# A change to a kernel

A Trainium2 kernel in Tile for eight cores. Each change is traced through the code before it is run; then its result is given, and at the end why.

## The inputs

From the reference program:

~~~python
D_MODEL = 1024
BATCH = 1
SEQ = 1024
DEPTH = 1
GRID_W = 64
CTX_LEN = 256
NA_HEADS = 8
NA_DH = 64
NA_W = NA_HEADS * NA_DH
NA_KH = 8
NA_KW = 16
GDN_HEADS = 4
GDN_DK = 128
GDN_DV = 128
GDN_W = GDN_HEADS * GDN_DV
GDN_QKV_W = 2 * GDN_HEADS * GDN_DK + GDN_W
GDN_CHUNK = 64
CONV_K = 5
ROPE_AXIS_DIM = GDN_DK // 2
ROPE_BASE = 10000.0
EPS = 1e-6
MIX_W = NA_W + GDN_W
IN_WIDTHS = (NA_W, NA_W, NA_W, NA_W, GDN_QKV_W, GDN_W, 2 * GDN_HEADS, 2 * GDN_HEADS)
IN_DIM = sum(IN_WIDTHS)
IN_SPLITS = tuple(int(s) for s in np.cumsum(IN_WIDTHS)[:-1])
kernel_name = 'hybrid_natten_gdn_diffusion_block'
_drawn_inputs = setup_float32
def setup_float32(seed: int = 0) -> dict:
    key = jax.random.key(0)
    ks = jax.random.split(key, 16)
    f32 = jnp.float32
    nrm = lambda kk, shape, s: jax.random.normal(kk, shape, f32) * s
    x = nrm(ks[0], (BATCH, SEQ, D_MODEL), 1.0)
    c = nrm(ks[1], (BATCH, D_MODEL), 1.0)
    ctx = nrm(ks[2], (BATCH, CTX_LEN, D_MODEL), 1.0)
    c_ctx = nrm(ks[3], (D_MODEL,), 1.0)
    w_ada = nrm(ks[4], (DEPTH, D_MODEL, 3 * D_MODEL), 0.5 * D_MODEL ** -0.5)
    b_ada = nrm(ks[5], (DEPTH, 3 * D_MODEL), 0.01)
    g_pre = 1.0 + nrm(ks[6], (DEPTH, D_MODEL), 0.02)
    g_post = 1.0 + nrm(ks[7], (DEPTH, D_MODEL), 0.02)
    w_in = nrm(ks[8], (DEPTH, D_MODEL, IN_DIM), D_MODEL ** -0.5)
    conv_w = nrm(ks[9], (DEPTH, CONV_K, GDN_QKV_W), CONV_K ** -0.5)
    rpb = nrm(ks[10], (DEPTH, NA_HEADS, 2 * NA_KH - 1, 2 * NA_KW - 1), 0.1)
    A_log = jnp.log(jax.random.uniform(ks[11], (DEPTH, 2, GDN_HEADS), f32, 1.0, 16.0))
    dt = jnp.exp(jax.random.uniform(ks[12], (DEPTH, 2, GDN_HEADS), f32,
                                    math.log(1e-3), math.log(1e-1)))
    dt_bias = dt + jnp.log(-jnp.expm1(-dt))
    gdn_norm_w = 1.0 + nrm(ks[13], (DEPTH, GDN_DV), 0.02)
    w_out = nrm(ks[14], (DEPTH, MIX_W, D_MODEL), MIX_W ** -0.5)
    return {'x': x, 'c': c, 'ctx': ctx, 'c_ctx': c_ctx, 'w_ada': w_ada, 'b_ada': b_ada,
            'g_pre': g_pre, 'g_post': g_post, 'w_in': w_in, 'conv_w': conv_w, 'rpb': rpb,
            'A_log': A_log, 'dt_bias': dt_bias, 'gdn_norm_w': gdn_norm_w, 'w_out': w_out}
def setup_float32(seed=0):
    import zlib
    import numpy as np
    out = dict(_drawn_inputs(seed))
    spreads = {}
    factors = {'b_ada': 4.821, 'g_pre': 6.551, 'g_post': 8.0, 'rpb': 8.0, 'gdn_norm_w': 8.0}
    for name, (base, spread) in spreads.items():
        noise = np.random.default_rng([zlib.crc32(name.encode()), seed]).standard_normal(out[name].shape)
        drawn = base * np.exp(spread * noise) if base else spread * noise
        out[name] = jnp.asarray(drawn.astype(out[name].dtype))
    for name, factor in factors.items():
        out[name] = (out[name] * factor).astype(out[name].dtype)
    return out
def setup_inputs():
    return {k: jnp.asarray(v).astype(jnp.bfloat16) for k, v in setup_float32(0).items()}
~~~

## The kernel

This version passes the check below. Parts that the changes do not touch are left out, as marked.

~~~python
import numpy as np
import ml_dtypes
from concourse import mybir
import concourse.bass as bass
from concourse.libnrt import get_dma_mask_from_physical, logical_to_physical_core_id
from concourse.kernels.custom_comms.mesh import (
    tile_mesh_allgather_device,
    tile_mesh_alltoall_device,
)
AF = mybir.ActivationFunctionType
ALU = mybir.AluOpType
AX = mybir.AxisListType
BF = mybir.dt.bfloat16
HF = mybir.dt.float16
F32 = mybir.dt.float32
NEG = -1.0e30
G8 = [list(range(8))]
KSET = [(0, 4), (0, 4), (0, 5), (1, 6), (2, 7), (3, 8), (4, 8), (4, 8)]
LEVELS = [1, 2, 4, 8, 16, 32, 64]
def input_shard_spec():
    a8 = ("core_a", "core_b", "hbm")
    return {"w_ada": (None, None, a8), "x": (None, a8, None), "ctx": (None, a8, None)}
def _bf(a):
    return np.ascontiguousarray(np.asarray(a, np.float32).astype(ml_dtypes.bfloat16))
def _hf(a):
    return np.ascontiguousarray(np.asarray(a, np.float32).astype(np.float16))
def _mkap(ap, dims):
    from concourse.ap import AP
    return AP(tensor=ap.tensor, offset=ap.offset, ap=dims)
def _peers(arm):
    base = arm.logical - arm.logical % 8
    def to(r):
        ph = logical_to_physical_core_id(base + r, arm.node_id_4)
        return ph % 8, get_dma_mask_from_physical(int(arm) % 128, ph)
    return arm.logical % 8, to
def _arrivals(arm):
    base = arm.logical - arm.logical % 8
    me = int(arm) % 128
    return sum(bin(get_dma_mask_from_physical(logical_to_physical_core_id(base + q, arm.node_id_4), me)).count("1") for q in range(8))
def _tables():
    t = {}
    eye = np.eye(128, dtype=np.float32)
    rev = eye[::-1].copy()
    dirc = np.zeros((2, 128, 2), np.float32)
    dirc[0, :, 1] = 1
# ... lines 46 to 53 left out
    C = np.concatenate([np.cos(ar), np.cos(ar), np.cos(ac), np.cos(ac)], 1)
    S = np.concatenate([-np.sin(ar), np.sin(ar), -np.sin(ac), np.sin(ac)], 1)
# ... lines 56 to 91 left out
def kernel(tc, ins, outs):
    nc = tc.nc
    out = outs[0]
    T = _tables()
    D = {k: nc.inline_tensor(v, name="tb_" + k) for k, v in T.items()}
    sy = nc.sync
    from contextlib import ExitStack
    with ExitStack() as es:
# ... lines 100 to 102 left out
        dp = es.enter_context(tc.tile_pool(name="dp", bufs=1, space=bass.MemoryType.DRAM))
        tmp = es.enter_context(tc.sbuf_pool(name="tmp", bufs=1))
        def bank(dt=F32, name="b"):
            return ps.tile([128, 512 if dt == F32 else 1024], dt, name=name, tag="b")
        def t_(shape, dt=HF, name=None, tag=None):
            return sb.tile(shape, dt, name=name, tag=tag or name)
# ... lines 109 to 138 left out
        pid_v = nc.vector.partition_id()
        dr_v = nc.vector.snap(pid_v % 2)
        pid_a = nc.scalar.partition_id()
        dr_a = nc.scalar.snap(pid_a % 2)
        pid_p = nc.gpsimd.partition_id()
        dr_p = nc.gpsimd.snap(pid_p % 2)
        pid_t = nc.tensor.partition_id()
        dr_t = nc.tensor.snap(pid_t % 2)
        hd_v = nc.vector.snap(pid_v // 2)
        bcol = nc.vector.snap(dr_v * 4 + pid_v // 2)
        wv = ins["w_in"][0].rearrange("(k p) n -> p k n", p=128)
        wg = t_([128, 8, 3, 128], BF, name="wg")
        alog = t_([128, 2], BF, name="alog")
        def ldg(s):
            sy.dma_start(out=wg[:, :, s, :], in_=wv[:, :, bass.ds(hd * 128 + (2048 + 512 * s), 128)])
        ldg(1)
        ldg(0)
# ... lines 156 to 158 left out
        nc.vector.memset(nhalf[:], -0.5)
        nc.vector.memset(ss[:, bass.ds(dr_v, 1)], 1.0)
        nc.vector.memset(ss[:, bass.ds(hd_v, 1)], 1.0)
        gg2 = t_([128, 42], F32, name="gg2")
        nc.vector.memset(gg2[:], 0.0)
# ... lines 164 to 172 left out
        scr = dp.tile([1, 640], BF, name="scr")
# ... lines 174 to 176 left out
        def warm(n, rhs):
            wm = bank(F32, "wm")
            w = rhs.shape[-1]
            for _ in range(n):
                last = nc.tensor.matmul(wm[:, 0:w], identb, rhs, start=True, stop=True)
            return last
# ... lines 183 to 187 left out
        def pt_(shape, name, dt=F32):
            return sb.tile(shape, dt, name=name)
        junk = tmp.tile([128, 1024], BF, name="junk", tag="junk", bufs=2)
        junk2 = tmp.tile([128, 1024], BF, name="junkb", tag="junk", bufs=2)
# ... lines 192 to 196 left out
        def rstd(r_, c_, n_):
            nc.vector.tensor_tensor(out=r_[:], in0=ss[0:n_, c_:c_ + 1], in1=ss[0:n_, c_ + 1:c_ + 2], op=ALU.add)
            nc.vector.tensor_scalar(out=r_[:], in0=r_[:], scalar1=1.0 / 1024, scalar2=1e-6, op0=ALU.mult, op1=ALU.add)
            return nc.gpsimd.tensor_tensor(out=r_[:], in0=r_[:], in1=nhalf[0:n_, 0:1], op=ALU.pow)
# ... lines 201 to 207 left out
        wm0 = bank(F32, "wm")
        nc.tensor.matmul(wm0[:, 0:128], identb, cb[:, bass.ds(dr_t * 128, 128)], start=True, stop=True)
        warm(2, cb[:])
        pX = [ps2.tile([128, 1024], F32, name=f"pX{i}", tag="na") for i in range(2)]
        def px_(k):
            return pX[k // 2 % 2][:, (k // 4 * 2 + k % 2) * 128:(k // 4 * 2 + k % 2) * 128 + 128]
# ... lines 214 to 220 left out
        for h in range(4):
            hv = pX[h % 2][:, h // 2 * 256:h // 2 * 256 + 256].rearrange("p (a b) -> p a b", a=2)
            hsl[h] = (nc.vector.tensor_copy if h % 2 else nc.scalar.copy)(out=hs[h][:], in_=hv)
        def send_h(cc, h):
            return cc.remote_dma_broadcast_einops(hT[h][:].rearrange("p r k c -> p r (k c)"), hs[h][:].rearrange("p k c -> p (k c)"),
                                                  remote_sem=cc.sems[h], repeat="R p f -> S p R f")
# ... lines 227 to 253 left out
        wtm = t_([128, 8, 208], BF, name="wtm")
        sy.dma_start(out=alog[:, 0:1], in_=ins["A_log"][0].rearrange("d h -> (d h)")[bass.ds(dr * 4 + hd, 1)].partition_broadcast(128))
        sy.dma_start(out=alog[:, 1:2], in_=ins["dt_bias"][0].rearrange("d h -> (d h)")[bass.ds(dr * 4 + hd, 1)].partition_broadcast(128))
        perm = t_([128, 128], name="perm")
        sy.dma_start(out=perm[:], in_=D["perm"][bass.ds(dr, 1)].rearrange("o p n -> (o p) n"))
        dirf = t_([128, 130], F32, name="dirf")
        sy.dma_start(out=dirf[:], in_=D["dirf"][bass.ds(dr, 1)].rearrange("o p n -> (o p) n"))
        permf = dirf[:, 0:128]
        with tc.issue_after(mpl.ins):
# ... lines 263 to 271 left out
        with tc.issue_after(msi.ins):
            cw = t_([128, 15], F32, name="cw")
            nc.vector.tensor_copy(out=cw[:].rearrange("p (s t o) -> p s t o", s=3, o=1), in_=cwp[:, 0:60].rearrange("p (t s h) -> p s t h", s=3, h=4)[:, :, :, bass.ds(hd_v, 1)])
            gps_ = pt_([128, 8], "gps_")
            nc.vector.tensor_copy(out=gps_[:], in_=gpp[:, 0:8])
# ... lines 277 to 289 left out
        nc.vector.tensor_tensor(out=madd[:], in0=mall[:].rearrange("p r (j v) -> p (r j) v", v=2),
                                in1=pvs[:, 16:40].unsqueeze(2).to_broadcast([128, 24, 2]), op=ALU.add)
        Gm = t_([128, 8, 2], F32, name="Gm")
        nc.vector.scalar_tensor_tensor(out=Gm[:], in0=madd[:, 8:16, :], scalar=1.0, in1=pvs[:, 40:48].unsqueeze(2).to_broadcast([128, 8, 2]),
                                       op0=ALU.add, op1=ALU.mult)
        shb = t_([128, 8], name="shb")
        nc.vector.tensor_copy(out=shb[:], in_=madd[:, 0:8, 0])
        wgs = t_([128, 8, 3, 128], name="wgs")
        def scaled(dst, src, k, eng):
            if eng == "v":
                return nc.vector.tensor_scalar(out=dst, in0=src, scalar1=Gm[:, k, 0:1], scalar2=None, op0=ALU.mult)
            if eng == "p":
                return nc.gpsimd.tensor_scalar(out=dst, in0=src, scalar1=Gm[:, k, 0:1], scalar2=None, op0=ALU.mult)
            return nc.scalar.activation(out=dst, in_=src, func=AF.Identity, scale=Gm[:, k, 0:1])
# ... lines 304 to 322 left out
        gnw = t_([128, 128], BF, name="gnw")
        wout = t_([128, 8, 1024], BF, name="wout")
        with tc.issue_after(trig.ins):
            nc.gpsimd.memset(ch[0:1, 0:1], 0.0)
            nc.gpsimd.memset(wtm[0:1, :, 192:193], 0.0)
            for w_ in (ropet, wtm, wqk, tri, gnw, wout, nmask, sel):
                nc.gpsimd.memset(w_[(slice(0, 1),) + (slice(None),) + (slice(0, 1),) * (len(w_.shape) - 2)], 0.0)
            nc.gpsimd.dma_start(out=scr[:, :], in_=zpad[:])
        sy.dma_start(out=ch[:], in_=D["ch"][:, :])
        rope = ropet[:].rearrange("p (t a c) -> p t a c", t=2, a=4)
        sy.dma_start(out=ropet[:], in_=D["rope"][bass.ds(dr, 1)].rearrange("o p n -> (o p) n"))
        sy.dma_start(out=wtm[:, :, 192:208], in_=wv[:, :, 4096:4112])
        sy.dma_start(out=wtm[:, :, 0:64], in_=wv[:, :, bass.ds(pid * 64 + 1024, 64)])
        sy.dma_start(out=wtm[:, :, 64:128], in_=wv[:, :, bass.ds(pid * 64 + 1536, 64)])
        sy.dma_start(out=wtm[:, :, 128:192], in_=wv[:, :, bass.ds(pid * 64 + 3584, 64)])
        sy.dma_start(out=wqk[:, :, 0:64], in_=wv[:, :, bass.ds(pid * 64, 64)])
        sy.dma_start(out=wqk[:, :, 64:128], in_=wv[:, :, bass.ds(pid * 64 + 512, 64)])
        sy.dma_start(out=tri[:], in_=D["tri"][:, :])
        sy.dma_start(out=gnw[:], in_=ins["gdn_norm_w"][0].partition_broadcast(128))
        rp = t_([15, 2, 31], BF, name="rp")
        sy.dma_start(out=rp[:, 0, :], in_=ins["rpb"][0, bass.ds(pid, 1)].rearrange("o a b -> (o a) b"))
        rv = rp[:, 0, 30:31]
        def rev_rp(aft):
            with tc.issue_after(aft.ins):
                nc.gpsimd.tensor_copy(out=rp[:, 1, :], in_=_mkap(rv, [list(rv.ap[0]), [-1, 31]]))
# ... lines 348 to 369 left out
        DT = [t_([128, 5, 128], name=f"DT{g}") for g in range(2)]
        lm5 = t_([128, 7, 5, 64], name="lm5")
        offd = t_([128, 128], name="offd")
        AU = [t_([128, 5, 128], name=f"AU{g}") for g in range(2)]
        def inits(aft):
            with tc.issue_after(aft.ins):
                for g in range(2):
                    nc.gpsimd.tensor_copy(out=Dm[g][:], in_=ident.unsqueeze(1).to_broadcast([128, 5, 128]))
                    nc.gpsimd.tensor_copy(out=DT[g][:], in_=ident.unsqueeze(1).to_broadcast([128, 5, 128]))
                for g in range(2):
                    pass
                nc.gpsimd.tensor_scalar(out=offd[:], in0=ident, scalar1=-1.0, scalar2=1.0, op0=ALU.mult, op1=ALU.add)
                for l in range(7):
                    nc.gpsimd.tensor_copy(out=lm5[:, l], in_=lmask[:, l:l + 1, :].to_broadcast([128, 5, 64]))
        O = t_([128, 14, 128], name="O")
        R = t_([128, 14, 128], name="R")
        OFF = (0, 4, 9)
        def chunk(s, n, d):
            if n < 2:
                return (O, R)[n][:, OFF[s] + 4, :]
            a = (n - 2) % 4
            return (O if n < 6 else R)[:, bass.ds(d * (3 - 2 * a) + a + OFF[s], 1), :].rearrange("p a b -> p (a b)")
        def QN(n, d):
            return chunk(0, n, d)
        ec = [0]
        def evac(out, in_):
            if ec[0] % 2 == 0:
                nc.scalar.copy(out=out, in_=in_)
            else:
                nc.vector.tensor_copy(out=out, in_=in_)
            ec[0] += 1
        def hx(k, lo, n):
            return hT[k // 2][:, lo:lo + n, k % 2, :]
        pbs = pt_([128, 3, 4], "pbs")
        def shift_rows(dst, w_, n):
            for k in range(8):
                nc.tensor.matmul(dst, w_(k), shb[:, k:k + 1].to_broadcast([128, n]), start=k == 0, stop=k == 7)
        def proj_own():
            pb = bank(F32, "pb")
            pj = {s: bank(F32, f"pj{s}") for s in (1, 0, 2)}
            for s in range(2):
                shift_rows(pb[:, 4 * s:4 * s + 4], lambda k: wg[:, k, s, :], 4)
            warm(2, cb[:])
            pjl = [None]
            def pj_(k, sl):
                for s in sl:
                    pjl[0] = nc.tensor.matmul(pj[s][:].rearrange("p (a b) -> p a b", b=128), wgs[:, k, s, :], hT[k // 2][:, bass.ds(dr_t * 4, 4), k % 2, :], start=k == 0, stop=k == 7)
            for k in range(2):
                pj_(k, (1, 0))
            with tc.issue_after(pjl[0].ins):
                shift_rows(pb[:, 8:12], lambda k: wg[:, k, 2, :], 4)
            for k in range(2):
                pj_(k, (2,))
# ... lines 423 to 426 left out
            for s in (1, 0, 2):
                if s:
                    nc.scalar.activation(out=rawx[:, s, 2:514], in_=pj[s][:], func=AF.Identity, bias=pbs[:, s, 0:1])
                else:
                    nc.vector.tensor_scalar(out=rawx[:, s, 2:514], in0=pj[s][:], scalar1=pbs[:, s, 0:1], scalar2=None, op0=ALU.add)
            return pjl[0]
        rawc = t_([128, 2, 132], name="rawc")
        def proj_c():
            pj = bank(F32, "pj")
            for s in (1, 2):
                for k in range(8):
                    nc.tensor.matmul(pj[:, (s - 1) * 132:s * 132], wg[:, k, s, :], hc[:, k, bass.ds(dr_t * 128, 132)], start=k == 0, stop=k == 7)
            return nc.vector.tensor_copy(out=rawc[:], in_=pj[:, 0:264].rearrange("p (s c) -> p s c", s=2))
        def conv(s):
            pc = bank(F32, "pc")
            for a in (1, 2, 0, 3):
                for tap in range(5):
                    nc.tensor.matmul(pc[:, a * 128:(a + 1) * 128], rawx[:, s, a * 128 + tap:a * 128 + tap + 128], wd[:, s * 5 + tap, :], start=tap == 0, stop=tap == 4)
            nc.scalar.activation(out=O[:, OFF[s]:OFF[s] + 4, :], in_=pc[:].rearrange("p (a b) -> p a b", b=128), func=AF.Silu)
        def conv_c():
            pc = bank(F32, "pcc")
            for s in (1, 2):
                for tap in range(5):
                    nc.tensor.matmul(pc[:, (s - 1) * 128:s * 128], rawc[:, s - 1, tap:tap + 128], wd[:, s * 5 + tap, :], start=tap == 0, stop=tap == 4)
            return nc.scalar.activation(out=O[:, 8:14:5, :], in_=pc[:, 0:256].rearrange("p (a b) -> p a b", b=128), func=AF.Silu)
        Bq = t_([128, 12, 128], BF, name="Bq")
        def Bn(h):
            d0, n = ((0, 4), (4, 3), (1, 5))[h]
            v = Brev[:, 2 * d0, 63:64]
            return _mkap(v, [list(v.ap[0]), [128, n], [64, 2], [-1, 64]])
        zs = t_([128, 8, 128], name="zs")
        def tokproj(n):
            pz = bank(F32, "pz")
            w = 64 if n < 2 else 192
            pzv = pz[:, 0:2 * w].rearrange("p (a c) -> p a c", a=2)
            for a in range(2):
                for k in range(8):
                    h = hc[:, k, a * 128 + 2:a * 128 + 130] if n < 2 else hT[k // 2][:, n + a - 2, k % 2, :]
                    nc.tensor.matmul(pz[:, a * w:(a + 1) * w], h, wtm[:, k, 0:w], start=k == 0, stop=k == 7)
            if n >= 2:
                zt = tmp.tile([128, 2, 128], F32, name="zt", tag="zt", bufs=1)
# ... lines 468 to 470 left out
        def baproj():
            wba = t_([128, 8, 2], name="wba")
            for c in range(2):
              with tc.issue_after(rwi.ins):
                nc.vector.tensor_copy(out=wba[:, :, c:c + 1], in_=wtm[:, :, bass.ds(bcol + (192 + 8 * c), 1)])
            yield
            pb = bank(F32, "pba")
            def part(lo, hi):
                for n in range(lo, hi):
                    for k in range(8):
                        h = hc[:, k, 128 * n + 2:128 * n + 130] if n < 2 else hT[k // 2][:, n - 2, k % 2, :]
                        nc.tensor.matmul(pb[:, 2 * n:2 * n + 2], h, wba[:, k, :], start=k == 0, stop=k == 7)
            part(0, 5)
# ... lines 484 to 495 left out
        def sumsq(src, dst, n, mul):
            for a in range(n):
                jk = tmp.tile([128, 128], HF, name="jk", tag="jk", bufs=2)
                nc.scalar.activation(out=jk[:], in_=src[:, a, :], func=AF.Square, accum_out=dst[:, a:a + 1])
            nc.vector.tensor_scalar(out=dst[:, 0:n], in0=dst[:, 0:n], scalar1=mul, scalar2=mul * 1e-6, op0=ALU.mult, op1=ALU.add)
            return nc.gpsimd.tensor_tensor(out=dst[:, 0:n], in0=dst[:, 0:n], in1=nhalf[:, 0:n], op=ALU.pow)
        def l2n(src, dst, n):
            for a in range(n):
                li = nc.vector.tensor_scalar(out=src[:, a, :], in0=src[:, a, :], scalar1=dst[:, a:a + 1], scalar2=None, op0=ALU.mult)
            return li
        def do_rope(xv):
            r1_ = tmp.tile([128, 4, 128], HF, name="r1_", tag="r1_", bufs=2)
            r2_ = tmp.tile([128, 4, 128], HF, name="r2_", tag="r2_", bufs=2)
            nc.vector.tensor_tensor(out=r1_[:], in0=xv, in1=rope[:, 0, :, :], op=ALU.mult)
            xw = xv.rearrange("p a (x h d) -> p (a x) h d", x=2, h=2)
            sw = rope[:, 1, :, :].rearrange("p a (x h d) -> p (a x) h d", x=2, h=2)
            rw = r2_[:].rearrange("p a (x h d) -> p (a x) h d", x=2, h=2)
            for h in range(2):
                nc.vector.tensor_tensor(out=rw[:, :, h, :], in0=xw[:, :, 1 - h, :], in1=sw[:, :, h, :], op=ALU.mult)
            nc.vector.tensor_tensor(out=xv, in0=r1_[:], in1=r2_[:], op=ALU.add)
# ... lines 516 to 519 left out
        def na_proj(g, part=None):
            n = 512 if g < 2 else 256
            if part != 1:
                npj[g] = bank(F32, "pj")
            pj = npj[g]
            for k in range(8) if part is None else range(4 * part, 4 * part + 4):
                if g < 2:
                    napl[0] = nc.tensor.matmul(pj[:].rearrange("p (a b) -> p a b", b=128), wqk[:, k, :], hx(k, 4 * g, 4), start=k == 0, stop=k == 7)
                else:
                    nc.tensor.matmul(pj[:, 0:256], wqk[:, k, :], hc[:, k, 2:258], start=k == 0, stop=k == 7)
            if part == 0:
                return
            if g < 2:
                nc.scalar.mul(out=qa[:, g * 512:g * 512 + n], in_=pj[0:64, 0:n], mul=-0.125)
            nc.vector.tensor_copy(out=ka[:, g * 512:g * 512 + n], in_=pj[64:128, 0:n])
# ... lines 535 to 550 left out
        for k in range(8):
# ... lines 552 to 556 left out
            elif e == "p":
                hkp = nc.gpsimd.tensor_scalar(out=hk, in0=hk, scalar1=Gm[:, k, 0:1], scalar2=madd[:, k, 0:1], op0=ALU.mult, op1=ALU.add)
            else:
                nc.scalar.activation(out=hk, in_=hk, func=AF.Identity, scale=Gm[:, k, 0:1], bias=madd[:, k, 0:1])
        rev_rp(hkp)
        sy.dma_start(out=scr[0, 48:48 + 465].rearrange("(a b) -> a b", b=31), in_=rp[:, 1, :])
        for a2 in range(2):
            src = _mkap(scr[0, 31 * (1 - a2):31 * (1 - a2) + 1], [[1, 64], [31, 14], [1, 64]])
            sy.dma_start(out=Brev[a2 * 64:(a2 + 1) * 64, :, :], in_=src)
        sy.dma_start(out=wout[:], in_=ins["w_out"][0].rearrange("(k p) n -> p k n", p=128))
        kqT = t_([128, 10, 2, 128], name="kqT", tag="wgs")
        kvp = t_([128, 10, 2, 128], name="kvp")
        kp, vp = kvp[:, :, 0, :], kvp[:, :, 1, :]
        def pqpp(lo, aft=None, cp=None):
            pq = bank(F32, "pq")
            w = 2 if lo else 1
            for n in (lo, lo + 1):
                c = (n - lo) * w * 128
# ... lines 575 to 577 left out
            def ev():
                (nc.scalar.copy if lo >= 6 else nc.vector.tensor_copy)(out=kqT[:, lo:lo + 2, 0:w, :], in_=pq[:, 0:w * 256].rearrange("p (a w b) -> p a w b", a=2, w=w))
            if aft is not None:
                with tc.issue_after(aft.ins):
                    ev()
            else:
                ev()
            pp_ = bank(F32, "pp")
            for n in (lo, lo + 1):
                c = (n - lo) * 256
                nc.tensor.matmul(pp_[:, c:c + 128], perm[:], chunk(1, n, dr_t), start=True, stop=True)
                nc.tensor.matmul(pp_[:, c + 128:c + 256], perm[:], chunk(2, n, dr_t), start=True, stop=True)
            (cp or nc.scalar.copy)(out=kvp[:, lo:lo + 2], in_=pp_[:].rearrange("p (a w b) -> p a w b", a=2, w=2))
        bap = baproj()
        next(bap)
# ... lines 593 to 615 left out
        def xmi(g, ls):
            for l in ls:
                xl = nc.gpsimd.tensor_copy(out=Xm[g][:, l], in_=ident.unsqueeze(1).to_broadcast([128, 5, 128]))
            return xl
        with tc.issue_after(ptrig.ins):
# ... lines 621 to 645 left out
        AQ = t_([128, 10, 2, 128], name="AQ", tag="AQ")
        dec = t_([128, 10, 128], name="dec", tag="xx0")
        def mk_AQ(n):
            pk = bank(F32, "pkk")
            w = 2 if n >= 2 else 1
            nc.tensor.matmul(pk[:, 0:w * 128], kqT[:, n, 0, :], kqT[:, n, 0:w, :].rearrange("p a b -> p (a b)"), start=True, stop=True)
            nc.vector.scalar_tensor_tensor(out=AQ[:, n, 0:w, :], in0=pk[:, 0:w * 128].rearrange("p (a b) -> p a b", b=128), scalar=beta[:, n:n + 1],
                                           in1=dec[:, n:n + 1, :].to_broadcast([128, w, 128]), op0=ALU.mult, op1=ALU.mult)
# ... lines 654 to 660 left out
        gz = t_([128, 4, 128], name="gz")
        agi = t_([128, 8, 128], name="agi", tag="agi")
        nm = pt_([128, 8], "nm")
        nmc = pt_([128, 8], "nmc")
        rcp = pt_([128, 8], "rcp")
        sums = pt_([128, 8], "sums")
        def na_geo(i):
            j0, j1 = KSET[i]
            nk = j1 - j0
            b0 = (j0 - i + 3) if i in (0, 1, 6, 7) else 7 + (j0 - i + 2)
            return j0, nk, b0, nk * 128 + 256
        Ps, PTs = {}, {}
        def na_S(i):
            j0, nk, b0, W = na_geo(i)
            pS = ps2.tile([128, 1024], F32, name="pSc", tag="na")
            qi = qa[:, i * 128:(i + 1) * 128]
            with tc.issue_after(nas[0].ins):
                nc.tensor.matmul(pS[:, nk * 128:W], qi, ka[:, 1024:1280], start=True, stop=True)
            nc.tensor.matmul(pS[:, 0:512], qi, ka[:, j0 * 128:j0 * 128 + 512], start=True, stop=True)
            if nk == 5:
                nc.tensor.matmul(pS[:, 512:640], qi, ka[:, j0 * 128 + 512:j0 * 128 + 640], start=True, stop=True)
            nc.vector.tensor_reduce(out=nmc[:, i:i + 1], in_=pS[:, nk * 128:W], axis=AX.X, op=ALU.min)
            nc.vector.tensor_tensor_reduce(out=pS[:, 0:nk * 128], in0=pS[:, 0:nk * 128], in1=Bq[:, b0:b0 + nk, :].rearrange("p a b -> p (a b)"),
                                           scale=1.0, scalar=nmc[:, i:i + 1], op0=ALU.add, op1=ALU.min, accum_out=nm[:, i:i + 1])
            P = tmp.tile([128, 896], HF, name="P", tag="P", bufs=2)
            nc.scalar.activation(out=P[:, 0:W], in_=pS[:, 0:W], func=AF.Exp, scale=-1.0, bias=nm[:, i:i + 1], accum_out=sums[:, i:i + 1])
            Ps[i] = P
        def na_T(i):
            j0, nk, b0, W = na_geo(i)
            pT = bank(HF, "pTt")
            for a in range(nk + 2):
                nc.tensor.transpose(pT[:, a * 128:(a + 1) * 128], Ps[i][:, a * 128:(a + 1) * 128], ident)
            PT = tmp.tile([128, 896], HF, name="PT", tag="PT", bufs=2)
            nc.scalar.copy(out=PT[:, 0:W], in_=pT[:, 0:W])
            PTs[i] = PT
        def na_O(i):
            j0, nk, b0, W = na_geo(i)
            PT = PTs[i]
            pO = bank(F32, "pO")
            vch = [j0 + a + 2 for a in range(nk)] + [0, 1]
            for a, vc in enumerate(vch):
                nc.tensor.matmul(pO[:, 0:64], PT[:, a * 128:(a + 1) * 128], Vaug[:, vc, :], start=a == 0, stop=a == nk + 1)
            nc.vector.reciprocal(out=rcp[:, i:i + 1], in_=sums[:, i:i + 1])
            nc.vector.scalar_tensor_tensor(out=ani[:, i:i + 1, 0:64], in0=pO[:, 0:64].unsqueeze(1), scalar=rcp[:, i:i + 1], in1=zs[:, i:i + 1, 0:64], op0=ALU.mult, op1=ALU.mult)
        def half(ap, b, par):
            return ap.rearrange("p (n t b) -> p t n b", t=2, b=b)[:, par]
        def halves(ap, b, par):
            return ap.rearrange("p a (n t b) -> p t (a n) b", t=2, b=b)[:, par]
        xml = [None]
        def unit(g):
            eng = nc.gpsimd if g else nc.vector
            with ExitStack() as e2:
                if not g:
                    e2.enter_context(tc.issue_after(xml[0].ins))
                eng.tensor_tensor(out=AU[g][:], in0=AQ[:, g * 5:g * 5 + 5, 0, :], in1=offd[:].unsqueeze(1).to_broadcast([128, 5, 128]), op=ALU.mult)
                return eng.tensor_tensor(out=AU[g][:], in0=AU[g][:], in1=ident.unsqueeze(1).to_broadcast([128, 5, 128]), op=ALU.add)
        def inv_X(l, b, g):
            px = bank(F32, "px")
            for a in range(5):
                nas[0] = nc.tensor.matmul(px[:, a * 64:(a + 1) * 64].rearrange("p (n b) -> p n b", b=b), AU[g][:, a, :] if l else AQ[:, g * 5 + a, 0, :], half(Dm[g][:, a, :], b, 0), start=True, stop=True)
            xml[0] = nc.vector.tensor_tensor(out=halves(Xm[g][:, l], b, 0), in0=px[:, 0:320].rearrange("p (n b) -> p n b", b=b),
                                    in1=lm5[:, l].rearrange("p a (n b) -> p (a n) b", b=b), op=ALU.mult)
        def inv_D(l, b, g):
            pd = bank(F32, "pdd")
            if l == 0:
                nc.tensor.matmul(pd[:, 0:320].rearrange("p (n b) -> p n b", b=b), ident, halves(Dm[g][:], b, 0), start=True, stop=False)
            for a in range(5):
                o = pd[:, a * 64:(a + 1) * 64].rearrange("p (n b) -> p n b", b=b)
                nc.tensor.matmul(o, DT[g][:, a, :], half(Xm[g][:, l, a, :], b, 0), start=l > 0, stop=l > 0 or a == 4)
            (nc.vector.tensor_copy if g and l == 6 else nc.scalar.copy)(out=halves(Dm[g][:], b, 0), in_=pd[:, 0:320].rearrange("p (n b) -> p n b", b=b))
            if l < 6:
                pe = bank(F32, "pe")
                if l == 0:
                    nc.tensor.matmul(pe[:, 0:320].rearrange("p (n b) -> p n b", b=b), ident, halves(DT[g][:], b, 1), start=True, stop=False)
                for a in range(5):
                    o = pe[:, a * 64:(a + 1) * 64].rearrange("p (n b) -> p n b", b=b)
                    nc.tensor.matmul(o, Xm[g][:, l, a, :], half(DT[g][:, a, :], b, 1), start=l > 0, stop=l > 0 or a == 4)
                if g:
                    nc.scalar.copy(out=halves(DT[g][:], b, 1), in_=pe[:, 0:320].rearrange("p (n b) -> p n b", b=b))
                else:
                    nc.vector.tensor_copy(out=halves(DT[g][:], b, 1), in_=pe[:, 0:320].rearrange("p (n b) -> p n b", b=b))
        Yt = t_([128, 10, 128], name="Yt", tag="wd")
        ZT = t_([128, 10, 128], name="ZT", tag="rawx")
        Mt = t_([128, 10, 128], name="Mt", tag="wada")
        QT = t_([128, 10, 128], name="QT")
        def yz1(lo, hi):
            p1 = bank(F32, "p1")
            for n in range(lo, hi):
                nc.tensor.matmul(p1[:, (n - lo) * 128:(n - lo + 1) * 128], Dm[n // 5][:, n % 5, :], bkd[:, n, :], start=True, stop=True)
            nc.scalar.copy(out=Yt[:, lo:hi, :], in_=v5(p1, 0, hi - lo))
            lx = max(lo, 2)
            if lx < hi:
                p3 = bank(F32, "p3")
                for n in range(lx, hi):
                    yl = nc.tensor.matmul(p3[:, (n - lx) * 128:(n - lx + 1) * 128], Dm[n // 5][:, n % 5, :], qkT[:, n, :], start=True, stop=True)
                nc.vector.tensor_copy(out=ZT[:, lx:hi, :], in_=v5(p3, 0, hi - lx))
                return yl
        def yz2(lo, hi):
            p2 = bank(F32, "p2")
            for n in range(lo, hi):
                nc.tensor.matmul(p2[:, (n - lo) * 128:(n - lo + 1) * 128], nkg[:, n, :], Yt[:, n, :], start=True, stop=True)
            nc.scalar.copy(out=Mt[:, lo:hi, :], in_=v5(p2, 0, hi - lo))
            lx = max(lo, 2)
            if lx < hi:
                p4 = bank(F32, "p4")
                for n in range(lx, hi):
                    o = p4[:, (n - lx) * 128:(n - lx + 1) * 128]
                    nc.tensor.matmul(o, nkg[:, n, :], ZT[:, n, :], start=True, stop=False)
                    nc.tensor.matmul(o, qd[:, n, :], perm[:], start=False, stop=True)
                (nc.scalar.copy if lo >= 5 else nc.vector.tensor_copy)(out=QT[:, lx:hi, :], in_=v5(p4, 0, hi - lx))
        St = [t_([128, 128], name=f"St{n}") for n in range(10)]
        def scan(n):
            if n < 9:
                pS = bank(F32, "pS")
                nc.tensor.matmul(pS[:, 0:128], Yt[:, n, :], vp[:, n, :], start=True, stop=n == 0)
                if n:
                    nc.tensor.matmul(pS[:, 0:128], Mt[:, n, :], St[n][:], start=False, stop=True)
                    nc.vector.scalar_tensor_tensor(out=St[n + 1][:], in0=St[n][:], scalar=gl[:, n:n + 1], in1=pS[:, 0:128], op0=ALU.mult, op1=ALU.add)
                else:
                    nc.vector.tensor_copy(out=St[n + 1][:], in_=pS[:, 0:128])
            if n >= 2:
                po = bank(F32, "po")
                nc.tensor.matmul(po[:, 0:128], ZT[:, n, :], vp[:, n, :], start=True, stop=False)
                sl = nc.tensor.matmul(po[:, 0:128], QT[:, n, :], St[n][:], start=False, stop=True)
                nc.scalar.copy(out=agi[:, bass.ds(dr_a * (7 - 2 * (n - 2)) + n - 2, 1), :], in_=po[:, 0:128].unsqueeze(1))
                return sl
        gp = bank(F32, "gp")
        nc.tensor.matmul(gp[0:42, 32:160], gg2[:], tri[:], start=True, stop=True)
        nc.tensor.matmul(gp[:, 0:10], tri[:], gg, start=True, stop=True)
        gpi2 = nc.tensor.matmul(gp[:, 16:26], ones_f[:], gg, start=True, stop=True)
        hl = t_([42, 128], name="hl")
        nc.vector.tensor_scalar(out=hl[:], in0=gp[0:42, 32:160], scalar1=1.0 / 16, scalar2=None, op0=ALU.mult)
        hli = nc.vector.scalar_tensor_tensor(out=hl[32:42, :], in0=gp[32:42, 32:160], scalar=1.0 / 16, in1=hl[32:42, :], op0=ALU.mult, op1=ALU.subtract)
        ngc = pt_([128, 10], "ngc")
        nc.vector.tensor_scalar(out=ngc[:], in0=gp[:, 0:10], scalar1=-1.0, scalar2=None, op0=ALU.mult)
        eg = pt_([128, 10], "eg")
        nc.scalar.activation(out=eg[:], in_=gp[:, 0:10], func=AF.Exp)
        gl = pt_([128, 10], "gl")
        nc.scalar.activation(out=gl[:], in_=gp[:, 16:26], func=AF.Exp)
        ek = pt_([128, 10], "ek")
        nc.vector.tensor_tensor(out=ek[:], in0=gp[:, 16:26], in1=ngc[:], op=ALU.add)
        nc.scalar.activation(out=ek[:], in_=ek[:], func=AF.Exp)
        kk2 = pt_([128, 10], "kk2")
        nc.vector.tensor_tensor(out=kk2[:], in0=ek[:], in1=beta[:], op=ALU.mult)
        kk3 = pt_([128, 10], "kk3")
        nc.vector.tensor_scalar(out=kk3[:], in0=eg[:], scalar1=-1.0, scalar2=None, op0=ALU.mult)
        def v5(p, lo, hi):
            return p[:, lo * 128:hi * 128].rearrange("p (a b) -> p a b", b=128)
        def mk_dec(lo, hi):
            pd = ps2.tile([128, 1024], F32, name="pd", tag="na")
            nc.tensor.matmul(v5(pd, 0, hi - lo), identb, negm.unsqueeze(1).to_broadcast([128, hi - lo, 128]), start=True, stop=False)
            for n in range(lo, hi):
                nc.tensor.matmul(pd[:, (n - lo) * 128:(n - lo + 1) * 128], sel[:, n * 128:(n + 1) * 128], hl[:], start=False, stop=n == hi - 1)
            for n in range(lo, hi):
                nc.scalar.activation(out=dec[:, n, :], in_=pd[:, (n - lo) * 128:(n - lo + 1) * 128], func=AF.Exp, bias=ngc[:, n:n + 1])
        nas = [gpi2]
        tokproj(6)
        mk_dec(0, 2)
        mk_dec(2, 5)
        pqpp(4)
        pqpp(0)
        egp = bank(F32, "egp")
        nc.tensor.matmul(egp[:, 0:10], permf, eg[:], start=True, stop=True)
        egn = pt_([128, 10], "egn")
        nc.vector.tensor_copy(out=egn[:], in_=egp[:, 0:10])
        def mk_bk(n):
            nc.gpsimd.tensor_scalar(out=bkd[:, n, :], in0=kp[:, n, :], scalar1=kk2[:, n:n + 1], scalar2=None, op0=ALU.mult)
            nc.gpsimd.tensor_scalar(out=nkg[:, n, :], in0=kp[:, n, :], scalar1=kk3[:, n:n + 1], scalar2=None, op0=ALU.mult)
        for n in range(5):
            mk_AQ(n)
        def second():
            for n in range(5, 10):
                mk_AQ(n)
            with tc.issue_after(xml_.ins):
                ui = unit(1)
            with tc.issue_after(ui.ins):
                xmi(1, (2,))
                xmi(0, (5,))
                xmi(1, (3,))
                xmi(0, (6,))
                xmi(1, (4, 5, 6))
                for n in range(10):
                    mk_bk(n)
        def mk_qd():
            for n in range(2, 10):
                nc.gpsimd.tensor_scalar(out=qd[:, n, :], in0=QN(n, dr_p), scalar1=egn[:, n:n + 1], scalar2=None, op0=ALU.mult)
        fill = {0: (lambda: (pqpp(6), pqpp(8)), lambda: (mk_dec(5, 7), mk_dec(7, 10), second())),
                1: (lambda: na_proj(0), lambda: na_proj(2)),
                2: (lambda: na_S(0), lambda: (tokproj(8), tokproj(0), gzc())),
                3: (lambda: na_S(1), lambda: (na_proj(1), na_T(0), mk_qd())),
                4: (lambda: na_S(2), lambda: (na_T(1), na_O(0))),
                5: (lambda: na_S(3), lambda: (na_T(2), na_O(1), gzx())),
                6: (lambda: na_S(4), lambda: (yz1(0, 3), yz1(3, 5), na_T(3), na_O(2))),
                7: (lambda: (yz2(0, 3), scan(0), yz2(3, 5)),
                    lambda: (scan(1), na_S(5), scan(2), na_T(4)))}
        def gzc():
            nc.gpsimd.tensor_scalar(out=gzi[:], in0=zs[:, :, 64:128], scalar1=0.5, scalar2=None, op0=ALU.mult)
        def gzx():
            tile_mesh_alltoall_device(tc, gzo[:], gzi[:], "R p S f -> S p R f", replica_groups=G8, stream="gz")
            nc.gpsimd.tensor_tensor(out=gz[:].rearrange("p h (t c) -> p h t c", t=2), in0=gzo[:].rearrange("p (h t) c -> p h t c", t=2),
                                    in1=gnw[:].rearrange("p (t c) -> p t c", t=2).unsqueeze(1).to_broadcast([128, 4, 2, 64]), op=ALU.mult)
        for t in range(8):
            if t < 7:
                inv_X(t, LEVELS[t], 0)
            if t == 0:
                unit(0)
            if t >= 1:
                inv_X(t - 1, LEVELS[t - 1], 1)
            fill[t][0]()
            if t < 7:
                inv_D(t, LEVELS[t], 0)
            if t >= 1:
                inv_D(t - 1, LEVELS[t - 1], 1)
            fill[t][1]()
        yz1(5, 7)
        scan(3)
        yz1(7, 10)
        na_O(3)
        scan(4)
        yz2(5, 7)
        na_S(6)
        na_T(5)
        scan(5)
        yz2(7, 10)
        na_O(4)
        scan(6)
        na_S(7)
        scan(7)
        na_T(6)
        na_O(5)
        scan(8)
        na_T(7)
        scan(9)
        na_O(6)
        na_O(7)
        gdg = t_([128, 8, 128], name="gdg")
        for k in range(8):
            nc.vector.tensor_scalar(out=gdg[:, k, :], in0=identb, scalar1=ggc[:, k:k + 1], scalar2=None, op0=ALU.mult)
        grow = t_([128, 1024], F32, name="grow")
        for h in range(2):
            pg = bank(F32, "pg")
            nc.tensor.matmul(pg[:, :], ones_b[:], gdg[:, 4 * h:4 * h + 4, :].rearrange("p a b -> p (a b)"), start=True, stop=True)
            nc.vector.tensor_copy(out=grow[:, h * 512:(h + 1) * 512], in_=pg[:, :])
        mixT = t_([128, 4, 128], name="mixT", tag="PdX")
        mixG = [t_([128, 2, 128], name=f"mixG{i}") for i in range(2)]
        py = [ps2.tile([128, 1024], F32, name=f"py{i}", tag="na") for i in range(2)]
        def out_na(h, m):
            nc.tensor.matmul(py[h][:, 0:512], mixT[:, m, :], wout[:, m, h * 512:(h + 1) * 512], start=m == 0, stop=False)
        warm(7, wout[:, 0, 0:512])
        sq = pt_([128, 1], "sq")
        nc.scalar.activation(out=sq[:], in_=agi[:, 7, 0:1], func=AF.Square)
        nc.scalar.activation(out=sq[:], in_=sq[:], func=AF.Sqrt)
        ago = t_([128, 8, 128], name="ago")
        tile_mesh_alltoall_device(tc, ago[:], agi[:], "R p S f -> S p R f", replica_groups=G8, stream="gdn")
        ano = t_([128, 8, 64], name="ano")
        tile_mesh_alltoall_device(tc, ano[:], ani[:], "R p S f -> S p R f", replica_groups=G8, stream="na")
        po = [bank(F32, f"pog{i}") for i in range(2)]
        for i in range(2):
            for h in (2 * i, 2 * i + 1):
                o = po[i][:, h % 2 * 128:h % 2 * 128 + 128]
                nc.tensor.matmul(o, ident[:], ago[:, 2 * h, :], start=True, stop=False)
                nc.tensor.matmul(o, rev[:], ago[:, 2 * h + 1, :], start=False, stop=True)
        pmx = bank(HF, "pmx")
        for m in range(4):
            nc.tensor.transpose(pmx[0:64, m * 128:(m + 1) * 128], ano[:, 2 * m, 0:64], ident[:])
            nc.tensor.transpose(pmx[64:128, m * 128:(m + 1) * 128], ano[:, 2 * m + 1, 0:64], ident[:])
        nc.vector.tensor_copy(out=mixT[:], in_=pmx[:, 0:512].rearrange("p (a b) -> p a b", b=128))
        for h in range(2):
            for m in range(4):
                out_na(h, m)
        sso = [pt_([128, 2], f"sso{i}") for i in range(2)]
        rso = [pt_([128, 2], f"rso{i}") for i in range(2)]
        mg = [t_([128, 2, 128], name=f"mg{i}") for i in range(2)]
        dg = [t_([128, 2, 128], name=f"dg{i}") for i in range(2)]
        def gate(i):
            nc.vector.tensor_tensor(out=mg[i][:], in0=po[i][:, 0:256].rearrange("p (a b) -> p a b", b=128), in1=gz[:, 2 * i:2 * i + 2, :], op=ALU.mult)
        gate(1)
        for i in range(2):
            for h in range(2):
                jk = tmp.tile([128, 128], HF, name="jko", tag="jk", bufs=2)
                nc.scalar.activation(out=jk[:], in_=po[i][:, h * 128:(h + 1) * 128], func=AF.Square, accum_out=sso[i][:, h:h + 1])
            nc.scalar.activation(out=rso[i][:], in_=sso[i][:], func=AF.Sqrt, scale=1.0 / 128, bias=epsc[:, 0:1])
            if i == 0:
                gate(0)
            nc.vector.reciprocal(out=rso[i][:], in_=rso[i][:])
            for h in range(2):
                nc.vector.tensor_scalar(out=dg[i][:, h, :], in0=ident, scalar1=rso[i][:, h:h + 1], scalar2=None, op0=ALU.mult)
        for i in range(2):
            pmg = bank(F32, "pmg")
            for h in range(2):
                nc.tensor.matmul(pmg[:, h * 128:(h + 1) * 128], mg[i][:, h, :], dg[i][:, h, :], start=True, stop=True)
            if i:
                nc.vector.tensor_copy(out=mixG[1][:], in_=pmg[:, 0:256].rearrange("p (a b) -> p a b", b=128))
            else:
                nc.scalar.copy(out=mixG[0][:], in_=pmg[:, 0:256].rearrange("p (a b) -> p a b", b=128))
        ssy = pt_([128, 2], "ssy")
        for h in range(2):
            for m in range(4):
                nc.tensor.matmul(py[h][:, 0:512], mixG[m // 2][:, m % 2, :], wout[:, 4 + m, h * 512:(h + 1) * 512], start=False, stop=m == 3)
        for h in range(2):
            junk = tmp.tile([128, 1024], BF, name="junk3", tag="junk", bufs=2)
            nc.scalar.activation(out=junk[:, 0:512], in_=py[h][:, 0:512], func=AF.Square, accum_out=ssy[:, h:h + 1])
            if h == 0:
                b0 = pt_([128, 1], "b0")
                nc.vector.tensor_scalar(out=b0[:], in0=ssy[:, 0:1], scalar1=1.0 / 1024, scalar2=1e-6, op0=ALU.mult, op1=ALU.add)
        rsy = pt_([128, 1], "rsy")
        nc.scalar.activation(out=rsy[:], in_=ssy[:, 1:2], func=AF.Sqrt, scale=1.0 / 1024, bias=b0[:, 0:1])
        nc.vector.reciprocal(out=rsy[:], in_=rsy[:])
        NP = 4
        resb = [t_([128, 1024 // NP], BF, name=f"resb{c}") for c in range(NP)]
        fin = [t_([128, 8, 1024 // NP], BF, name=f"fin{c}", tag=f"hT{c}") for c in range(NP)]
        for c in range(NP):
            cs = slice(c * (1024 // NP), (c + 1) * (1024 // NP))
            res = tmp.tile([128, 1024 // NP], HF, name="res", tag="res", bufs=1)
            rl = nc.vector.scalar_tensor_tensor(out=res[:], in0=py[c // 2][:, c % 2 * 256:c % 2 * 256 + 256], scalar=rsy[:, 0:1], in1=grow[:, cs], op0=ALU.mult, op1=ALU.mult)
            rl = nc.vector.tensor_tensor(out=resb[c][:], in0=res[:], in1=xt[:, cs], op=ALU.add)
        with tc.collective(replica_groups=G8, sems=NP, stream="fin", shared_outs=[f[:] for f in fin]) as cc:
            for arm in tc.SwitchCoreId([mybir.EngineType.Pool], n=512):
                r, to = _peers(arm)
                pp, mm = to(0)
                for c in range(NP):
                    cc.remote_dma(fin[c][:, r, :], resb[c][:], remote_sem=cc.sems[c], pid=pp, routing_id=arm.pa.rid, dma_engine_mask=mm)
                if r == 0:
                    for c in range(NP):
                        cc.wait_inc(cc.sems[c], _arrivals(arm), acquire=[fin[c][:]])
        with tc.If(pid == 0):
            for c in range(NP):
                nc.sync.dma_start(out=out[0].rearrange("(r p) f -> p r f", p=128)[:, :, c * (1024 // NP):(c + 1) * (1024 // NP)], in_=fin[c][:])
~~~

## The check

Each version is built for the chip and then run in the instruction-level simulator with its race detector on. The run must end, and the outputs must be finite and agree with the reference within bounds. A version can fail by a data race, a semaphore race, a deadlock, NaN or inf, wrong values, a read of memory that it has not written, or a refusal by the build. The simulator fills memory that was never written with NaN and refuses most reads of bytes that still belong to an earlier tile. Tile gives a tile its slot at its first write; tiles of one tag take their slots in the order in which the code first writes them, while other ready work may be reordered; a deadlock over slots is found when the kernel is built. The race detector takes semaphore waits and drains, with what follows from them, as order. Queue order serves between TensorE's matmuls and transposes, except in the row-tile case below; on another engine it does not order a compute instruction's write after an earlier compute instruction's read, whatever the distance. It also counts as data races, when nothing orders them, two engines on one PSUM bank and 32-partition quadrant, reads included; two matmuls from different row tiles of one tiling mode into one bank and quadrant; and two Pool instructions in which different Q7 cores both read or both write the same 16 partitions, the cores being counted from each operand's start partition. A wait on an engine's compute instruction covers its earlier compute instructions. Most reads of SBUF or PSUM bytes last written under another tensor's name are refused, padding included.

## Change 1, to the kernel above

~~~diff
--- before.py
+++ after.py
@@ -782,7 +782,10 @@
                 po = bank(F32, "po")
                 nc.tensor.matmul(po[:, 0:128], ZT[:, n, :], vp[:, n, :], start=True, stop=False)
                 sl = nc.tensor.matmul(po[:, 0:128], QT[:, n, :], St[n][:], start=False, stop=True)
-                nc.scalar.copy(out=agi[:, bass.ds(dr_a * (7 - 2 * (n - 2)) + n - 2, 1), :], in_=po[:, 0:128].unsqueeze(1))
+                if n % 2:
+                    nc.vector.tensor_copy(out=agi[:, bass.ds(dr_v * (7 - 2 * (n - 2)) + n - 2, 1), :], in_=po[:, 0:128].unsqueeze(1))
+                else:
+                    nc.scalar.copy(out=agi[:, bass.ds(dr_a * (7 - 2 * (n - 2)) + n - 2, 1), :], in_=po[:, 0:128].unsqueeze(1))
                 return sl
         gp = bank(F32, "gp")
         nc.tensor.matmul(gp[0:42, 32:160], gg2[:], tri[:], start=True, stop=True)
@@ -850,9 +853,9 @@
                 3: (lambda: na_S(1), lambda: (na_proj(1), na_T(0), mk_qd())),
                 4: (lambda: na_S(2), lambda: (na_T(1), na_O(0))),
                 5: (lambda: na_S(3), lambda: (na_T(2), na_O(1), gzx())),
-                6: (lambda: na_S(4), lambda: (yz1(0, 3), yz1(3, 5), na_T(3), na_O(2))),
-                7: (lambda: (yz2(0, 3), scan(0), yz2(3, 5)),
-                    lambda: (scan(1), na_S(5), scan(2), na_T(4)))}
+                6: (lambda: na_S(4), lambda: (yz1(0, 3), yz1(3, 5))),
+                7: (lambda: (yz2(0, 3), na_T(3), scan(0)),
+                    lambda: (na_O(2), yz2(3, 5), scan(1), yz1(5, 7)))}
         def gzc():
             nc.gpsimd.tensor_scalar(out=gzi[:], in0=zs[:, :, 64:128], scalar1=0.5, scalar2=None, op0=ALU.mult)
         def gzx():
@@ -872,16 +875,18 @@
             if t >= 1:
                 inv_D(t - 1, LEVELS[t - 1], 1)
             fill[t][1]()
-        yz1(5, 7)
+        na_S(5)
+        yz1(7, 10)
+        scan(2)
+        na_T(4)
+        na_O(3)
         scan(3)
-        yz1(7, 10)
-        na_O(3)
+        yz2(5, 7)
         scan(4)
-        yz2(5, 7)
         na_S(6)
+        yz2(7, 10)
+        scan(5)
         na_T(5)
-        scan(5)
-        yz2(7, 10)
         na_O(4)
         scan(6)
         na_S(7)
@@ -905,7 +910,7 @@
         mixG = [t_([128, 2, 128], name=f"mixG{i}") for i in range(2)]
         py = [ps2.tile([128, 1024], F32, name=f"py{i}", tag="na") for i in range(2)]
         def out_na(h, m):
-            nc.tensor.matmul(py[h][:, 0:512], mixT[:, m, :], wout[:, m, h * 512:(h + 1) * 512], start=m == 0, stop=False)
+            return nc.tensor.matmul(py[h][:, 0:512], mixT[:, m, :], wout[:, m, h * 512:(h + 1) * 512], start=m == 0, stop=False)
         warm(7, wout[:, 0, 0:512])
         sq = pt_([128, 1], "sq")
         nc.scalar.activation(out=sq[:], in_=agi[:, 7, 0:1], func=AF.Square)
@@ -924,10 +929,6 @@
         for m in range(4):
             nc.tensor.transpose(pmx[0:64, m * 128:(m + 1) * 128], ano[:, 2 * m, 0:64], ident[:])
             nc.tensor.transpose(pmx[64:128, m * 128:(m + 1) * 128], ano[:, 2 * m + 1, 0:64], ident[:])
-        nc.vector.tensor_copy(out=mixT[:], in_=pmx[:, 0:512].rearrange("p (a b) -> p a b", b=128))
-        for h in range(2):
-            for m in range(4):
-                out_na(h, m)
         sso = [pt_([128, 2], f"sso{i}") for i in range(2)]
         rso = [pt_([128, 2], f"rso{i}") for i in range(2)]
         mg = [t_([128, 2, 128], name=f"mg{i}") for i in range(2)]
@@ -935,20 +936,25 @@
         def gate(i):
             nc.vector.tensor_tensor(out=mg[i][:], in0=po[i][:, 0:256].rearrange("p (a b) -> p a b", b=128), in1=gz[:, 2 * i:2 * i + 2, :], op=ALU.mult)
         gate(1)
+        nc.vector.tensor_copy(out=mixT[:], in_=pmx[:, 0:512].rearrange("p (a b) -> p a b", b=128))
+        for m in range(4):
+            nl = out_na(0, m)
+        gate(0)
         for i in range(2):
             for h in range(2):
                 jk = tmp.tile([128, 128], HF, name="jko", tag="jk", bufs=2)
                 nc.scalar.activation(out=jk[:], in_=po[i][:, h * 128:(h + 1) * 128], func=AF.Square, accum_out=sso[i][:, h:h + 1])
             nc.scalar.activation(out=rso[i][:], in_=sso[i][:], func=AF.Sqrt, scale=1.0 / 128, bias=epsc[:, 0:1])
-            if i == 0:
-                gate(0)
             nc.vector.reciprocal(out=rso[i][:], in_=rso[i][:])
             for h in range(2):
                 nc.vector.tensor_scalar(out=dg[i][:, h, :], in0=ident, scalar1=rso[i][:, h:h + 1], scalar2=None, op0=ALU.mult)
         for i in range(2):
             pmg = bank(F32, "pmg")
             for h in range(2):
-                nc.tensor.matmul(pmg[:, h * 128:(h + 1) * 128], mg[i][:, h, :], dg[i][:, h, :], start=True, stop=True)
+                nl = nc.tensor.matmul(pmg[:, h * 128:(h + 1) * 128], mg[i][:, h, :], dg[i][:, h, :], start=True, stop=True)
+            if i == 0:
+                for m in range(4):
+                    nl = out_na(1, m)
             if i:
                 nc.vector.tensor_copy(out=mixG[1][:], in_=pmg[:, 0:256].rearrange("p (a b) -> p a b", b=128))
             else:
~~~

### Trace

1. Hunks in order.
 - `scan`: for odd n, the copy of `po` to `agi` moves to `nc.vector.tensor_copy` indexed with `dr_v`. Even n keeps `nc.scalar.copy` with `dr_a`. Touches `agi` and a "b" bank.
 - `fill[6]`/`fill[7]`: `na_T(3)` and `na_O(2)` move from trip 6 to trip 7, `yz2(3, 5)` to a later place, `scan(2)`, `na_S(5)` and `na_T(4)` out of the loop, and `yz1(5, 7)` in. Tags "b", "na", "P", "PT".
 - Tail: reordered `na_*`, `yz*` and `scan` calls, on the same tags.
 - `out_na` returns its matmul; nothing printed uses `nl`.
 - The old `mixT` copy and the eight `out_na` calls are removed at that place.
 - The `mixT` copy now follows `gate(1)`, then `out_na(0, m)`, then `gate(0)`. `out_na(1, m)` follows the matmuls of the first `pmg`.

2. Is the new vector write to `agi` legal and in range? The offset is `dr_v * (7 - 2 * (n - 2)) + n - 2`. For n=3 it is 5·dr+1, giving 1 or 6; n=5 gives 3 or 4; n=7 gives -3·dr+5, so 5 or 2; n=9 gives -7·dr+7, so 7 or 0. Even n gives 0/7, 2/5, 4/3 and 6/1. On either parity the eight values are 0 to 7, each once. `dr_v = nc.vector.snap(pid_v % 2)` belongs to the engine that uses it. The operand is one fp32 PSUM input to an fp16 SBUF output, shapes `[128, 1, 128]` on both sides. The Trainium skill's PSUM page lets VectorE read any dtype there; the narrow-write rule concerns PSUM outputs only.

3. Do two writers of `agi` race? The row sets are disjoint, so no byte has two writers. Readers are `in_=agi[:, 7, 0:1]` on ScalarE and the "gdn" alltoall. Row 7 comes from n=9 (vector) for dr=0 and from n=2 (scalar) for dr=1. Tile records accesses to `agi` and emits the semaphores for both engines, so the reader waits on each. A dynamic row at worst makes Tile see overlap and add a wait, which points back in program order only. The bank of `po` has one TensorE writer and then one reader, under the same tile.

4. Is the data for each moved call written earlier in the code? At t=6, `inv_D(6, 64, 0)` precedes `fill[6][1]`, so `Dm[0]` is final for `yz1(0, 3)` and `yz1(3, 5)`. At t=7, `inv_D(6, 64, 1)` precedes `fill[7][1]`, so `Dm[1]` is final before `yz1(5, 7)`, which reads `Dm[1][:, 0:2]`. Had it stood in `fill[7][0]` it would have read an unfinished inverse; it does not. The `bkd` rows come from `mk_bk`, run for all ten n inside `second()` at t=0; `qd` comes from `mk_qd` at t=3.

5. Scan chain by hand.
 - `scan(0)` needs `Yt` 0 (t=6) and writes `St[1]`.
 - `scan(1)` needs `Mt` 1 from `yz2(0, 3)`, in the preceding `fill[7][0]`.
 - `scan(2)` needs `Mt` 2, `ZT` 2 and `QT` 2. In `yz2(0, 3)` lx=2, so `QT[:, 2:3]` is written; `ZT[:, 2:3]` comes from `yz1(0, 3)`.
 - `scan(3)` and `scan(4)` need `yz2(3, 5)`, in `fill[7][1]`.
 - `scan(5)` and `scan(6)` need `yz2(5, 7)`, placed before `scan(4)`.
 - `scan(7)` to `scan(9)` need `yz2(7, 10)`, placed before `scan(5)`, itself after `yz1(7, 10)`.
 All ten scans remain, in order, each after its data.

6. Could the "P" ring (`bufs=2`) lock? P4 is first written in `na_S(4)` at t=6 and takes P2's slot, freed by `na_T(2)` at t=5. P5 (`na_S(5)` after the loop) takes P3's, freed by `na_T(3)` in `fill[7][0]`. P6 needs `na_T(4)`, which stands before `na_S(6)`. P7 needs `na_T(5)`, which comes after `na_S(6)` and before `na_S(7)`. Every release precedes its claimant.

7. The "PT" ring, also two slots: PT3 (`na_T(3)`) takes PT1's, freed by `na_O(1)` at t=5. PT4 takes PT2's: `na_O(2)` is in `fill[7][1]`, `na_T(4)` later. PT5 needs `na_O(3)`, directly after `na_T(4)` and before `na_T(5)`. PT6 needs `na_O(4)`, which precedes `na_T(6)`; PT7 needs `na_O(5)`, which precedes `na_T(7)`. Calls for `na_S`, `na_T` and `na_O` 0 to 7 each occur exactly once, so all of `ani` is written.

8. The "b" and "na" banks: the pools' buffer counts are in left-out lines. Each `na_*`, `yz*` and `scan` helper writes its bank and evacuates it from operands already available, so none of these evacuations waits on a later bank claim. "na" tiles keep the order `na_S(0..7)`, then `py[0]`, `py[1]`. After the "gdn" and "na" alltoalls, "b" claims remain `po[0]`, `po[1]`, `pmx`, `pmg`, `pmg`. The `pmx` reader, the `mixT` copy, still precedes the first `pmg`, so a freed slot exists for the second one as before. `tc.issue_after(nas[0].ins)` in `na_S(5)` now names a matmul of t=7's `inv_X(6, 64, 1)`, still earlier in the code.

9. Does `gate(0)` before the squares collide with ScalarE on `po[0]`? VectorE reads `po[0][:, 0:256]` and ScalarE reads the same bank in Square; the PSUM page counts even two reads as a collision. Both accesses go through one tile, and Tile's bank tracker serializes any same-bank pair of two engines within a tensor; the Square therefore waits for `gate(0)`. For i=1, `gate(1)` comes first in the code and is held the same way. The removed `if i == 0: gate(0)` leaves nothing unwritten: `mg[0]` now comes earlier, before its `pmg` matmul.

10. Is accumulation in `py` intact? `out_na(0, 0..3)` opens with start at m=0 on the bank of `py[0][:, 0:512]`, exactly 2 KiB. `out_na(1, 0..3)` opens `py[1]` after the two `pmg` matmuls, in another bank, so no clear hits an open group. The closing loop adds `mixG` with `start=False` and `stop=m == 3` for h=0 and then h=1, after both groups have opened. `mixT` is written before `out_na(0, 0)`, which is its first read.

11. Cycle between queues? VectorE runs `gate(1)` (needs `po[1]`, `gz`), the `mixT` copy (needs `pmx`), then `gate(0)`. TensorE needs `mixT` for `out_na(0)` after the transposes, and `mg`, `dg` for `pmg`. `dg` needs `rso` from ScalarE, which needs only `po` and the gates. `out_na(1)` needs `mixT` alone. No edge points backwards. No SBUF tile is added.

12. Weighing: no fault was met. The riskiest new access is the vector write of `agi` at a `dr_v` row beside scalar writes. It is closed by the disjoint offsets of step 2 and by Tile's wait of both engines before `in_=agi[:, 7, 0:1]` and the alltoall. The second risk, `gate(0)` against the Square on `po[0]`, is closed by same-tensor bank serialization. The bank counts in left-out lines are the remaining uncertainty. The forecast is that the version passes.

Verdict before the run: it passes the check (chance of passing: 90 in 100).

### Result

The version passed the check.

## Why change 1 passed

A near version read memory that it had not written, or went out of bounds:

~~~text
concourse.bass_interp.WorkerFailure: Worker process crashed during simulation: 1 (exit code 1), 2 (exit code 1), 3 (exit code 1), 4 (exit code 1), 5 (exit code 1), 6 (exit code 1), 7 (exit code 1), 8 (exit code 1)
Worker 1 raised RuntimeError: Attempt to read data for sbuf tensor mixT_2819 (id: 173) accessed memory that's potentially conflicting with
- PdX_180 (line 108, id: 35)
(The other workers' errors are in this exception's `raised`, and on stderr.)
~~~

From that version to this one:

~~~diff
--- before.py
+++ after.py
@@ -930,6 +930,4 @@
             nc.tensor.transpose(pmx[0:64, m * 128:(m + 1) * 128], ano[:, 2 * m, 0:64], ident[:])
             nc.tensor.transpose(pmx[64:128, m * 128:(m + 1) * 128], ano[:, 2 * m + 1, 0:64], ident[:])
-        for m in range(4):
-            nl = out_na(0, m)
         sso = [pt_([128, 2], f"sso{i}") for i in range(2)]
         rso = [pt_([128, 2], f"rso{i}") for i in range(2)]
@@ -940,4 +938,6 @@
         gate(1)
         nc.vector.tensor_copy(out=mixT[:], in_=pmx[:, 0:512].rearrange("p (a b) -> p a b", b=128))
+        for m in range(4):
+            nl = out_na(0, m)
         gate(0)
         for i in range(2):
~~~

The version holds because `mixT` is written before anything reads it. Change 1 removes the copy into `mixT` and the `out_na` loops from after the transposes and rebuilds them after `gate(1)`. There `nc.vector.tensor_copy(out=mixT[:], in_=pmx[:, 0:512]...)` stands before the four `nl = out_na(0, m)`, whose stationary operand is `mixT[:, m, :]`. Tile records dependencies from accesses in code order, so each matmul waits for the copy.

The near version had the same copy, but its `out_na(0, m)` loop stood above it, straight after the `pmx` transposes. A read written earlier in the code cannot depend on a later write. `mixT` is made with `tag="PdX"` and shares its slot with an earlier tile, so the bytes still belonged to that tile. The message names the pair: a read of `mixT_2819` conflicting with `PdX_180`, raised in worker 1; all eight workers crashed, and the other seven errors are not printed. Moving the loop below the copy is the whole difference between the versions.

The rule, from the code and the message together: a tile must be written in the code before its first read, and in the simulator most reads of a reused slot's bytes that still belong to the earlier tile yield a refusal rather than old data. `out_na(1, m)` stands later still, after the first `pmg` matmuls. The passing kernel had the copy above all eight `out_na` calls.

On a chip. No chip run of this version is shown, and a pass in the simulator leaves that open.

The trace in hindsight. The forecast was right. Step 10 decided it: "`mixT` is written before `out_na(0, 0)`, which is its first read", which is exactly the order the near version broke. It did not mention that `tag="PdX"` makes the slot reused.

Step 11 is false in "needs only `po` and the gates": the Sqrt giving `rso` also takes `bias=epsc[:, 0:1]`, and `dg` further needs VectorE's reciprocal. Its "`out_na(1)` needs `mixT` alone" is false too: `out_na` also reads `wout[:, m, ...]`, and its first matmul needs the slot for `py[1]`. No cycle follows.

Recounted and true: the `agi` rows, the P and PT rings, the scan order.

Step 8 rested on left-out bank counts; the pass settles that no slot deadlock was found. Step 12 ranked the `agi` write as riskiest; the near version's run shows that the `mixT` order, which step 12 did not list, was also a place where the change could break.

To carry over. When a block that fills a tile and the loop that reads it are taken out and put back in pieces, check that the write still stands above every read in the code, above all for a tile whose `tag` reuses an earlier tile's slot.
